# A change to a kernel

A Trainium2 kernel in Tile. Each change is traced through the code before it is run; then its result is given, and at the end why.

## The inputs

From the reference program:

~~~python
D_MODEL = 1024
BATCH = 1
SEQ = 256
DEPTH = 2
N_EVEN = (DEPTH + 1) // 2
N_ODD = DEPTH // 2
NSA_HEADS = 8
NSA_KV_HEADS = 2
NSA_GROUP = NSA_HEADS // NSA_KV_HEADS
NSA_HEAD_DIM = 64
CMP_BLOCK = 32
CMP_STRIDE = 16
SLC_BLOCK = 64
SLC_TOP_N = 16
SLC_LOCAL = 2
WINDOW = 512
Q_BLOCK = 128
FORCED_SCORE = 1e6
GDN_HEADS = 4
GDN_HEAD_DIM = 128
GDN_CONV = 4
GDN_CHUNK = 64
POOL_SIZES = (2, 4, 8, 16)
POOL_GROUP = D_MODEL // 4
D_FF = 2816
N_EXPERTS = 8
TOP_K = 2
D_FF_EXPERT = 3584
ROPE_THETA = 10000.0
LN_EPS = 1e-5
NORM_EPS = 1e-6
DN_ALPHA = (2 * DEPTH) ** 0.25
DN_BETA = (8 * DEPTH) ** -0.25
NSA_Q = NSA_HEADS * NSA_HEAD_DIM
NSA_KV = NSA_KV_HEADS * NSA_HEAD_DIM
NSA_GATES = 3 * NSA_HEADS
GDN_W = GDN_HEADS * GDN_HEAD_DIM
IN_SPLITS = (NSA_Q,) + (NSA_KV,) * 6 + (NSA_GATES,) + (GDN_W,) * 4 + (GDN_HEADS, GDN_HEADS)
D_IN = sum(IN_SPLITS)
D_MIX = NSA_Q + GDN_W
kernel_name = "hybrid_nsa_gdn_pool_moe"
F32 = jnp.float32
~~~

The reference program's inputs, by name, type and shape:

~~~text
x: float32 [1, 256, 1024]
ev_w_in: float32 [1, 1024, 3360]
ev_cmp_pe_k: float32 [1, 32, 64]
ev_cmp_w_k: float32 [1, 32, 64, 64]
ev_cmp_pe_v: float32 [1, 32, 64]
ev_cmp_w_v: float32 [1, 32, 64, 64]
ev_conv_w: float32 [1, 4, 1536]
ev_a_log: float32 [1, 4]
ev_dt_bias: float32 [1, 4]
ev_gdn_norm: float32 [1, 128]
ev_w_out: float32 [1, 1024, 1024]
ev_ln1_g: float32 [1, 1024]
ev_ln1_b: float32 [1, 1024]
ev_ffn_wg: float32 [1, 1024, 2816]
ev_ffn_wu: float32 [1, 1024, 2816]
ev_ffn_wd: float32 [1, 2816, 1024]
ev_ln2_g: float32 [1, 1024]
ev_ln2_b: float32 [1, 1024]
od_pool_w: float32 [1, 4, 256, 256]
od_pool_scale: float32 [1, 1024]
od_ln1_g: float32 [1, 1024]
od_ln1_b: float32 [1, 1024]
od_router_w: float32 [1, 1024, 8]
od_exp_wg: float32 [1, 8, 1024, 3584]
od_exp_wu: float32 [1, 8, 1024, 3584]
od_exp_wd: float32 [1, 8, 3584, 1024]
od_ln2_g: float32 [1, 1024]
od_ln2_b: float32 [1, 1024]
~~~

## The kernel

This version passes the check below. Parts that the changes do not touch are left out, as marked.

~~~python
import math
from contextlib import ExitStack, contextmanager
from types import SimpleNamespace
import numpy as np
import concourse.bass as bass
import concourse.tile as tile
from concourse import mybir
from concourse._compat import with_exitstack
F32 = mybir.dt.float32
F32R = mybir.dt.float32r
I32 = mybir.dt.int32
BF16 = mybir.dt.bfloat16
AF = mybir.ActivationFunctionType
OP = mybir.AluOpType
AX = mybir.AxisListType
PSUM = bass.MemoryType.PSUM
P = 128
S = 256
TT = S // P
D = 1024
KT = D // P
NH, NKV, HD = 8, 2, 64
NCMP, CSTRIDE = 15, 16
GH = 4
CH = 64
DFF = 2816
NE = 8
DFE = 3584
ALPHA = 4.0 ** 0.25
LN_EPS = 1e-5
NORM_EPS = 1e-6
RSQRT_SEED = 0x5F3759DF - (1 << 22) - (1 << 31)
BIG = 1e30
POOL_SIZES = (2, 4, 8, 16)
STG = 2048
HALF = STG // 2
FIRST = 600000
C = 96
ROUNDS = -(-S // C)
def _constants():
# ... lines 41 to 43 left out
    same = (col // CH) == (row // CH)
# ... lines 45 to 51 left out
    def table(pos):
        ang = (pos.astype(np.float32)[:, None] * inv[None, :]).astype(np.float32).astype(np.float64)
        c, s = np.cos(ang), np.sin(ang)
        return np.concatenate([c, c], 1), np.concatenate([-s, s], 1)
# ... lines 56 to 74 left out
    for b in (2, 4, 8, 16, 32):
        m = np.arange(HD) // b
        lv.append(((col // (2 * b)) == m[None, :]) & ((col // b) % 2 == 1))
    parts["lx"] = np.concatenate(lv, 1) * 1.0
    offs, mats, o = {}, [], 0
    for k, v in parts.items():
        offs[k] = (o, v.shape[1])
        o += v.shape[1]
        mats.append(np.broadcast_to(v, (P, v.shape[1])))
    consts = np.ascontiguousarray(np.concatenate(mats, 1).astype(np.float32))
    t = np.arange(S)
# ... lines 86 to 92 left out
CONSTS, OFFS, BANDS = _constants()
@with_exitstack
def hybrid_kernel(ctx, tc, consts, bands, x, ev_w_in, ev_cmp_pe_k, ev_cmp_w_k, ev_cmp_pe_v, ev_cmp_w_v, ev_conv_w,
                  ev_a_log, ev_dt_bias, ev_gdn_norm, ev_w_out, ev_ln1_g, ev_ln1_b, ev_ffn_wg, ev_ffn_wu,
                  ev_ffn_wd, ev_ln2_g, ev_ln2_b, od_pool_w, od_pool_scale, od_ln1_g, od_ln1_b, od_router_w,
                  od_exp_wg, od_exp_wu, od_exp_wd, od_ln2_g, od_ln2_b, out):
    nc = tc.nc
    V, A, T, DMA = nc.vector, nc.scalar, nc.tensor, nc.sync
    persist = ctx.enter_context(tc.tile_pool(name="persist", bufs=1))
    wpool = ctx.enter_context(tc.tile_pool(name="wpool", bufs=4))
    stage_a = ctx.enter_context(tc.tile_pool(name="stage_a", bufs=4))
    ps_tp = ctx.enter_context(tc.tile_pool(name="ps_tp", bufs=2, space=PSUM))
    gone = [0]
    @contextmanager
    def urgent(offset):
        with tc.high_priority(offset - gone[0]):
            first = tc.cur_priority
            yield
            gone[0] += tc.cur_priority - first
    stages = [(stage_a, 4)]
    ring = []
    def stage_tile():
        if not ring:
            for pool, n in stages:
                ring.extend([pool] * n)
        return ring.pop(0).tile([P, STG], F32, name="stg", tag="stg")
    def halves(t, b):
        return r3(t[:, :HALF], b), r3(t[:, HALF:], b)
    def bank(name, pool=None):
        return (pool or ps_mm).tile([P, 512], F32, name=name, tag="bank")
    def r3(ap, b):
        return ap.rearrange("p (a b) -> p a b", b=b)
    def wchunk(loads, b, after=None):
        st = stage_tile()
        width = sum(n for _, n in loads)
        o = 0
        a = None
        for src, n in loads:
            assert src.shape[0] == P
            k = src.shape[1]
            assert n == src.shape[2]
            a = k
            DMA.dma_start(out=r3(st[:, :k * b], b)[:, :, o:o + n], in_=src)
            o += n
        assert o == b
        parts = []
        step = max(1, a // 2) if a * b > HALF else a
        for a0 in range(0, a, step):
            n = step * b
            wh = wpool.tile([P, HALF], F32R, name="wh", tag="wh")
            wl = wpool.tile([P, HALF], F32R, name="wl", tag="wl", bufs=4)
            src = st[:, a0 * b:a0 * b + n]
            with tc.high_priority(100000):
                split(wh[:, :n], wl[:, :n], src, after)
            h3, l3 = r3(wh[:, :n], b), r3(wl[:, :n], b)
            parts += [(h3[:, i], l3[:, i]) for i in range(step)]
        return parts
    def split(hi, lo, src, after=None):
        if after is None:
            A.copy(out=hi, in_=src)
        else:
            A.activation(hi, src, AF.Copy, scale=after)
        V.tensor_tensor(out=lo, in0=src, in1=hi.bitcast(F32), op=OP.subtract)
    def mm3(acc, lh, ll, rh, rl, first, last):
        T.matmul(acc, lhsT=ll, rhs=rh, start=first, stop=False)
        T.matmul(acc, lhsT=lh, rhs=rl, start=False, stop=False)
        T.matmul(acc, lhsT=lh, rhs=rh, start=False, stop=last)
    def krows(w):
        return w.rearrange("(k p) n -> p k n", p=P)
    def bcast_rows(v, n):
        return bass.AP(tensor=v.tensor, offset=v.offset, ap=[[0, P], [1, n]])
    def rsqrt(pool, v, scale, eps, shape, tag):
        t = pool.tile(shape, F32, name=tag + "t", tag=tag + "t")
        y = pool.tile(shape, F32, name=tag + "y", tag=tag + "y")
        z = pool.tile(shape, F32, name=tag + "z", tag=tag + "z")
        V.tensor_scalar(t, v, 0.5 * scale, 0.5 * eps, op0=OP.mult, op1=OP.add)
        V.tensor_scalar(y.bitcast(I32), t.bitcast(I32), -0.5, float(RSQRT_SEED), op0=OP.mult, op1=OP.add)
        for _ in range(3):
            if shape[1] == 1:
                V.scalar_tensor_tensor(z, y, y, t, op0=OP.mult, op1=OP.mult)
            else:
                V.tensor_tensor(out=z, in0=y, in1=y, op=OP.mult)
                V.tensor_tensor(out=z, in0=z, in1=t, op=OP.mult)
            V.scalar_tensor_tensor(y, z, -1.5, y, op0=OP.add, op1=OP.mult)
        return y
    def residual_norm(pool, t, accs, g, b, tmp, alpha=ALPHA, y=None, sums=None, mid=None, then=None):
        r = xt[:, t, :] if y is None else y
        sm_ = pool.tile([P, 2], F32, name="lnsm", tag="lnsm") if sums is None else sums
        if sums is None:
            for nb in range(2):
                xs_ = r[:, nb * 512:(nb + 1) * 512]
                V.scalar_tensor_tensor(xs_, xs_, alpha, accs[nb], op0=OP.mult, op1=OP.add, accum_out=sm_[:, nb:nb + 1])
        V.tensor_scalar(sm_[:, 0:1], sm_[:, 0:1], sm_[:, 1:2], -1.0 / D, op0=OP.add, op1=OP.mult)
        junk = pool.tile([P, D], BF16, name="lnjk", tag="lnjk", bufs=1)
        vs = pool.tile([P, 1], F32, name="lnvs", tag="lnvs")
        A.activation(junk, r, AF.Square, bias=sm_[:, 0:1], accum_out=vs)
        V.scalar_tensor_tensor(tmp, r, sm_[:, 0:1], g, op0=OP.add, op1=OP.mult)
        if mid is not None:
            mid()
        rstd = rsqrt(pool, vs, 1.0 / D, LN_EPS, [P, 1], "lnr")
        if then is not None:
            then(rstd)
        for nb in range(2):
            hs_ = slice(nb * 512, (nb + 1) * 512)
            V.scalar_tensor_tensor(r[:, hs_], tmp[:, hs_], rstd, b[:, hs_], op0=OP.mult, op1=OP.add)
        return rstd
    def load_pair(v1, v2, t=None):
        t = stage_tile() if t is None else t
        DMA.dma_start(out=t[:, :D], in_=bcast_rows(v1, D))
        DMA.dma_start(out=t[:, D:], in_=bcast_rows(v2, D))
        return t[:, :D], t[:, D:]
    def load_vec(pool, v, tag, n=D):
        t = pool.tile([P, n], F32, name=tag, tag=tag)
        DMA.dma_start(out=t, in_=bcast_rows(v, n))
        return t
    NCON, NKEEP = consts.shape[1], OFFS["rc"][0]
    keep = persist.tile([P, NKEEP], F32, name="keep")
    DMA.dma_start(out=keep[:, :P], in_=consts[:, :P])
    xt = persist.tile([P, TT, D], F32, name="xt")
    xv = x[0].rearrange("(t p) d -> p t d", p=P)
    for t in range(TT):
        DMA.dma_start(out=xt[:, t, :], in_=xv[:, t, :])
    def cst(name, rows=P):
        o, n = OFFS[name]
        return keep[:rows, o:o + n] if o < NKEEP else con[:rows, o - NKEEP:o - NKEEP + n]
    ident = cst("ident")
    def transpose_x(src, hi, lo, t, f32=None):
        for g in range(KT // 4):
            tp = bank("xtp", ps_tp)
            for j in range(4):
                k = 4 * g + j
                T.transpose(tp[:, j * P:(j + 1) * P], src[:, k * P:(k + 1) * P], ident)
            v = r3(tp, P)
            sl = (slice(None), slice(4 * g, 4 * g + 4), slice(t * P, (t + 1) * P))
            if f32 is not None:
                A.copy(out=f32[:, 4 * g:4 * g + 4, :], in_=v)
            else:
                split(hi[sl], lo[sl], v)
    front = ExitStack()
    fps = ExitStack()
    ps_mm = fps.enter_context(tc.tile_pool(name="ps_fm", bufs=3, space=PSUM))
    ps_g = fps.enter_context(tc.tile_pool(name="ps_g", bufs=3, space=PSUM))
    fp = front.enter_context(tc.tile_pool(name="front", bufs=1, side="right"))
    fw = front.enter_context(tc.tile_pool(name="fwork", bufs=2, side="right"))
    con = fp.tile([P, NCON - NKEEP], F32, name="con")
    xh = fp.tile([P, KT, S], F32R, name="xh")
    xl = fp.tile([P, KT, S], F32R, name="xl")
    w_in = krows(ev_w_in[0])
    for t in range(TT):
        transpose_x(xt[:, t, :], xh, xl, t)
    gatew = wchunk([(w_in[:, :, 1280:1304], 24), (w_in[:, :, 3352:3360], 8)], 32)
    cwr = fp.tile([48, P], F32, name="cwr")
    DMA.dma_start(out=cwr, in_=ev_conv_w[0].rearrange("j (b p) -> (j b) p", p=P))
    dtb = load_vec(fp, ev_dt_bias[0], "dtb", GH)
    alog = load_vec(fp, ev_a_log[0], "alog", GH)
    kw = [wchunk([(w_in[:, :, 1816:2072], 256)], 256)]
    DMA.dma_start(out=con, in_=consts[:, NKEEP:])
    kw.append(wchunk([(w_in[:, :, 2072:2328], 256)], 256))
    gnorm = load_vec(fp, ev_gdn_norm[0], "gnorm", P)
    DMA.dma_start(out=keep[:, P:], in_=consts[:, P:NKEEP])
    pek = fp.tile([16, 2, P], F32, name="pek")
    DMA.dma_start(out=pek[:, 0], in_=ev_cmp_pe_k[0].rearrange("(a b) d -> a (b d)", b=2))
    DMA.dma_start(out=pek[:, 1], in_=ev_cmp_pe_v[0].rearrange("(a b) d -> a (b d)", b=2))
    tp = bank("cwt", ps_tp)
    T.transpose(tp[:, :48], cwr, cst("ident", 48)[:, :48])
    cw = fp.tile([P, 48], F32, name="cw")
    A.copy(out=cw, in_=tp[:, :48])
    h4 = [P, GH, P]
    sm = [P, TT, GH]
    def col4(ap):
        return ap[:, :, None].to_broadcast(h4)
    def row4(ap):
        return ap[:, None, :].to_broadcast(h4)
    def gt(name, t):
        return fp.tile(h4, F32, name=f"{name}{t}", tag=f"{name}{t}")
    def conv_proj(kind, loaded=None):
        ys = fp.tile([P, GH, S], F32, name="ys%d" % kind)
        for c in range(2):
            c0 = 1304 + kind * 512 + c * 256
            wc = loaded[c] if loaded else wchunk([(w_in[:, :, c0:c0 + 256], 256)], 256)
            for b in range(2):
                h = 2 * c + b
                bi = kind * 4 + h
                acc = bank("accg")[:, :S]
                for k in range(KT):
                    mm3(acc, wc[k][0][:, b * P:(b + 1) * P], wc[k][1][:, b * P:(b + 1) * P], xh[:, k, :], xl[:, k, :],
                        k == 0, k == KT - 1)
                y = ys[:, h, :]
                with tc.high_priority(100):
                    A.activation(y, acc, AF.Copy, scale=cw[:, 36 + bi:37 + bi])
                    for j, s in ((2, 1), (1, 2), (0, 3)):
                        V.scalar_tensor_tensor(y[:, s:], acc[:, :S - s], cw[:, j * 12 + bi:j * 12 + bi + 1], y[:, s:],
                                               op0=OP.mult, op1=OP.add)
        A.activation(ys, ys, AF.Silu)
        return ys
    tok, gd = {(i, t): gt("tok%d" % i, t) for i in (1, 2) for t in range(TT)}, {0: {}, 1: {}}
    E = SimpleNamespace()
    ss = fp.tile([P, 2, TT, GH], F32, name="ss")
    def tokens(kind, ys):
        for t in range(TT):
            tp = r3(bank("gtp", ps_g), P)
            for h in range(GH):
                T.transpose(tp[:, h, :], ys[:, h, t * P:(t + 1) * P], ident)
            if kind == 2:
                V.tensor_tensor(out=tok[2, t], in0=tp, in1=col4(E.betar[:, t, :]), op=OP.mult)
                continue
            for h in range(GH):
                jk = fw.tile([P, P], BF16, name="jk", tag="jk", bufs=1)
                A.activation(jk, tp[:, h, :], AF.Square, accum_out=ss[:, kind, t, h:h + 1])
            if kind == 1:
                A.copy(out=tok[1, t], in_=tp)
    acc = bank("accs")[:32, :S]
    for k in range(KT):
        mm3(acc, *gatew[k], xh[:, k, :], xl[:, k, :], k == 0, k == KT - 1)
    smT = fp.tile([32, S], F32, name="smT")
    A.copy(out=smT, in_=acc)
    tp = bank("smt", ps_tp)
    for t in range(TT):
        T.transpose(tp[:, t * 32:(t + 1) * 32], smT[:, t * P:(t + 1) * P], cst("ident", 32)[:, :32])
    small = fp.tile([P, TT, 32], F32, name="small")
    A.copy(out=small, in_=r3(tp[:, :64], 32))
    sg = fp.tile([P, TT, 28], F32, name="sg")
    beta = sg[:, :, 24:28]
    gg = fp.tile(sm, F32, name="gg")
    with tc.high_priority(300):
# ... lines 318 to 320 left out
        nea = fp.tile([P, GH], F32, name="nea")
        A.activation(nea, alog, AF.Exp)
        ad = fp.tile(sm, F32, name="ad")
        V.tensor_tensor(out=ad, in0=small[:, :, 28:32], in1=dtb[:, None, :].to_broadcast(sm), op=OP.add)
        u1 = fp.tile(sm, F32, name="u1")
        V.scalar_tensor_tensor(u1, ad, -1.0, ad, op0=OP.mult, op1=OP.max)
        A.activation(u1, u1, AF.Exp, scale=-1.0)
        w1 = fp.tile(sm, F32, name="w1")
        V.tensor_scalar(w1, u1, 1.0, None, op0=OP.add)
        lnw = fp.tile(sm, F32, name="lnw")
        A.activation(lnw, w1, AF.Ln)
        V.tensor_scalar(w1, w1, -1.0, None, op0=OP.add)
        z0 = fp.tile(sm, F32, name="z0")
# ... lines 334 to 345 left out
        gcl = fp.tile([P, TT, 8], F32, name="gcl")
# ... lines 347 to 349 left out
    for t in range(TT):
        gr = r3(bank("gr", ps_g), P)
        for h in range(GH):
            T.matmul(gr[:, h, :], lhsT=gg[:, t, h:h + 1].to_broadcast([P, P]), rhs=cst("ucum"), start=True,
                     stop=True)
# ... lines 355 to 360 left out
        A.activation(d2, d2, AF.Exp)
        egr.append(e)
        dec.append(d1)
        dect.append(d2)
    ekd = fp.tile(sm, F32, name="ekd")
    V.tensor_tensor(out=ekd, in0=gcl[:, :, 4:8], in1=gc, op=OP.subtract)
    A.activation(ekd, ekd, AF.Exp)
    beg = fp.tile(sm, F32, name="beg")
    A.activation(beg, gc, AF.Exp)
    ysk = conv_proj(1, kw)
    with tc.high_priority(600):
        tokens(1, ysk)
        betar2 = fp.tile(sm, F32, name="betar2")
# ... lines 374 to 376 left out
        for t in range(TT):
            g = gd[t]
            kk = r3(bank("kk", ps_g), P)
            lm = dec[t]
            for h in range(GH):
                kh = ysk[:, h, t * P:(t + 1) * P]
                T.matmul(kk[:, h, :], lhsT=kh, rhs=kh, start=True, stop=True)
                V.scalar_tensor_tensor(lm[:, h, :], kk[:, h, :], betar2[:, t, h:h + 1], lm[:, h, :],
                                       op0=OP.mult, op1=OP.mult)
            tp = r3(bank("ltp", ps_g), P)
            for h in range(GH):
                T.transpose(tp[:, h, :], lm[:, h, :], ident)
            lt = gt("lt", t)
# ... lines 390 to 394 left out
        def transposed(t):
            tp = r3(bank("ttp", ps_tp), P)
            for h in range(GH):
                T.transpose(tp[:, h, :], gd[t]["Tm"][:, h, :], ident)
            A.copy(out=gd[t]["Tt"], in_=tp)
        for t in range(TT):
            transposed(t)
        for lvl in range(5):
            b = 2 << lvl
            for t in range(TT):
                g = gd[t]
                left = g["Tm"].rearrange("p h (n s b) -> p h n s b", s=2, b=b)[:, :, :, 0, :]
                xp = r3(bank("xp", ps_g)[:, :GH * HD], HD)
                for h in range(GH):
                    T.matmul(xp[:, h, :], lhsT=g["lt"][:, h, :], rhs=left[:, h], start=True, stop=True)
                xs = fw.tile([P, GH, HD], F32, name="xs", tag="xs")
                V.tensor_tensor(out=xs, in0=xp,
                                in1=cst("lx")[:, None, lvl * HD:(lvl + 1) * HD].to_broadcast([P, GH, HD]), op=OP.mult)
                yp = r3(bank("yp", ps_g)[:, :GH * HD], HD)
                for h in range(GH):
                    T.matmul(yp[:, h, :], lhsT=g["Tt"][:, h, :], rhs=xs[:, h, :], start=True, stop=True)
                V.tensor_tensor(out=left, in0=left, in1=yp.rearrange("p h (n b) -> p h n b", b=b), op=OP.subtract)
                transposed(t)
    def rope(src, nh, ctab, stab, rows, dst):
        t1 = fw.tile([P, 8, HD], F32, name="rp1", tag="rp1", bufs=1)
        t2 = fw.tile([P, 8, HD], F32, name="rp2", tag="rp2", bufs=1)
        t1, t2 = t1[:rows, :nh], t2[:rows, :nh]
        hf = HD // 2
        cb = ctab[:, None, :].to_broadcast([rows, nh, HD])
        sb = stab[:, None, :].to_broadcast([rows, nh, HD])
        V.tensor_tensor(out=t1, in0=src, in1=cb, op=OP.mult)
        V.tensor_tensor(out=t2[:, :, :hf], in0=src[:, :, hf:], in1=sb[:, :, :hf], op=OP.mult)
        V.tensor_tensor(out=t2[:, :, hf:], in0=src[:, :, :hf], in1=sb[:, :, hf:], op=OP.mult)
        for d in dst:
            V.tensor_tensor(out=d, in0=t1, in1=t2, op=OP.add)
    def tok_proj(c0, width, name="accn"):
        accs = [bank(name) for _ in range(TT)]
        if width == 512:
            parts = [(w_in[:, 4 * c:4 * c + 4, c0:c0 + 512], 4 * c) for c in range(2)]
        else:
            parts = [(w_in[:, :, c0:c0 + width], 0)]
        for src, k0 in parts:
            wc = wchunk([(src, width)], width)
            for t in range(TT):
                for k in range(len(wc)):
                    kk_ = k0 + k
                    mm3(accs[t][:, :width], xh[:, kk_, t * P:(t + 1) * P], xl[:, kk_, t * P:(t + 1) * P],
                        *wc[k], kk_ == 0, kk_ == KT - 1)
        return accs
    rc, rs = r3(cst("rc"), HD), r3(cst("rs"), HD)
    qT = fp.tile([P, 4, S], F32, name="nqT")
    KTt = fp.tile([P, NKV, 2, S], F32, name="nkT")
    Vt = fp.tile([P, TT, 2, NKV, HD], F32, name="nV")
    kraw = fp.tile([P, TT, 2, P], F32, name="kraw")
    def keys(br):
        for t in range(TT):
            kd2 = fw.tile([P, NKV, 2, HD], F32, name="kd2", tag="kd2")
            rope(r3(kraw[:, t, br], HD), NKV, rc[:, t, :], rs[:, t, :], P, [kd2[:, :, 0, :], kd2[:, :, 1, :]])
            tp = bank("ktp")
            for kv in range(NKV):
                T.transpose(tp[:, kv * P:(kv + 1) * P], kd2[:, kv].rearrange("p a b -> p (a b)"), ident)
            A.copy(out=KTt[:, :, br, t * P:(t + 1) * P], in_=r3(tp[:, :256], P))
    def delta_q():
        E.ysq = conv_proj(0)
        with tc.high_priority(900):
            tokens(0, E.ysq)
            rn = rsqrt(fp, ss, 1.0, NORM_EPS, [P, 2, TT, GH], "l2")
            E.betar = fp.tile(sm, F32, name="betar")
            V.tensor_tensor(out=E.betar, in0=rn[:, 1], in1=beta, op=OP.mult)
            E.rnq = fp.tile(sm, F32, name="rnq")
            V.tensor_scalar(E.rnq, rn[:, 0], float(P) ** -0.5, None, op0=OP.mult)
            V.tensor_tensor(out=beg, in0=beg, in1=betar2, op=OP.mult)
    def delta_v():
        E.ysv = conv_proj(2)
    def delta_rule():
        with tc.high_priority(0):
            tokens(2, E.ysv)
            for t in range(TT):
# ... lines 473 to 477 left out
                wb = r3(bank("wb", ps_g), P)
                for h in range(GH):
                    T.matmul(wb[:, h, :], lhsT=kbg[:, h, :], rhs=g["Tt"][:, h, :], start=True, stop=True)
                wT = gt("lt", t)
                A.copy(out=wT, in_=wb)
                ub = r3(bank("ub", ps_g), P)
                for h in range(GH):
                    T.matmul(ub[:, h, :], lhsT=g["Tt"][:, h, :], rhs=vb[:, h, :], start=True, stop=True)
                u = gt("dec", t)
# ... lines 487 to 489 left out
                ib = r3(bank("ib", ps_g), P)
                for h in range(GH):
                    T.matmul(ib[:, h, :], lhsT=ysk[:, h, ts_], rhs=E.ysq[:, h, ts_], start=True, stop=True)
                itr = dect[t]
# ... lines 494 to 499 left out
            for t in range(TT):
# ... lines 501 to 503 left out
                for c in range(P // CH):
                    r = slice(c * CH, (c + 1) * CH)
                    if state is None:
                        V.tensor_copy(vn[r], g["u"][r])
                    else:
                        sp = r3(bank("sp", ps_g), P)
                        for h in range(GH):
                            T.matmul(sp[r, h, :], lhsT=g["wT"][:, h, r], rhs=state[:, h, :], start=True, stop=True)
                        V.tensor_tensor(out=vn[r], in0=g["u"][r], in1=sp[r], op=OP.subtract)
                    if t < TT - 1 or c < P // CH - 1:
                        kv = r3(bank("kv", ps_g), P)
                        for h in range(GH):
                            T.matmul(kv[:, h, :], lhsT=g["kd"][r, h, :], rhs=vn[r, h, :], start=True, stop=True)
                        nst = fw.tile(h4, F32, name="state", tag="state")
                        if state is None:
                            A.copy(out=nst, in_=kv)
                        else:
                            last = c * CH + CH - 1
                            for h in range(GH):
                                V.scalar_tensor_tensor(nst[:, h, :], state[:, h, :], egr[t][:, h, last:last + 1],
                                                       kv[:, h, :], op0=OP.mult, op1=OP.add)
                    for h in range(GH):
                        if state is not None:
                            T.matmul(ob[r, h, :], lhsT=g["qg"][:, h, r], rhs=state[:, h, :], start=True, stop=False)
# ... lines 528 to 531 left out
                A.copy(out=o, in_=ob)
                E.og.append(o)
    def z_gate():
        E.zt = fp.tile([P, TT, 512], F32, name="zt")
        accs = tok_proj(2840, 512, "accz")
        for t in range(TT):
            A.activation(E.zt[:, t, :], accs[t], AF.Silu)
            zz = r3(E.zt[:, t, :], P)
            V.tensor_tensor(out=zz, in0=zz, in1=row4(gnorm), op=OP.mult)
    def sparse_qkv():
        accs = tok_proj(512, 512)
        E.cds = {}
        for t in range(TT):
            for i in range(2):
                E.cds[t, i] = fw.tile([P, NKV, 2, HD], F32, name="cd", tag="cd", bufs=4)
                A.copy(out=E.cds[t, i], in_=r3(accs[t][:, i * P:(i + 1) * P], HD)[:, :, None, :].to_broadcast([P, NKV, 2, HD]))
            A.copy(out=kraw[:, t, 0], in_=accs[t][:, 256:384])
            A.copy(out=Vt[:, t, 0].rearrange("p a b -> p (a b)"), in_=accs[t][:, 384:512])
        accs = tok_proj(1024, 256)
        for t in range(TT):
            A.copy(out=kraw[:, t, 1], in_=accs[t][:, :P])
            A.copy(out=Vt[:, t, 1].rearrange("p a b -> p (a b)"), in_=accs[t][:, P:256])
        accs = tok_proj(0, 512)
        for t in range(TT):
            qr = fw.tile([P, NH, HD], F32, name="qr", tag="qr")
            rope(r3(accs[t], HD), NH, rc[:, t, :], rs[:, t, :], P, [qr])
            tp = r3(bank("qtp"), P)
            for j in range(4):
                T.transpose(tp[:, j, :], qr[:, 2 * j:2 * j + 2, :].rearrange("p a b -> p (a b)"), ident)
            A.copy(out=qT[:, :, t * P:(t + 1) * P], in_=tp)
    def sparse_keys():
        keys(0)
        keys(1)
        E.KC = fp.tile([P, 32], F32, name="KC")
        E.VC = fp.tile([P, 4, HD], F32, name="VC")
        for i, wsrc in enumerate((ev_cmp_w_k, ev_cmp_w_v)):
# ... lines 568 to 576 left out
            pe = fw.tile([P, 16], F32, name="pe", tag="pe")
            A.copy(out=pe, in_=pt[:, :16])
            tb = fw.tile([P, 16, NKV, 16], F32, name="tb", tag="qr")
# ... lines 580 to 592 left out
            if i == 0:
                kcd = fw.tile([32, 2, HD], F32, name="kcd", tag="kcd", bufs=1)
# ... lines 595 to 598 left out
            else:
                v32 = fw.tile([32, HD], F32, name="v32", tag="v32", bufs=1)
# ... lines 601 to 606 left out
    def delta_out():
        with tc.high_priority(30):
            so = fp.tile(sm, F32, name="so")
            for t in range(TT):
                for h in range(GH):
                    jk = fw.tile([P, P], BF16, name="jk", tag="jk", bufs=1)
# ... lines 613 to 615 left out
            for t in range(TT):
                zz = r3(E.zt[:, t, :], P)
                tp = r3(bank("otp", ps_g), P)
                for h in range(GH):
                    V.scalar_tensor_tensor(E.og[t][:, h, :], E.og[t][:, h, :], rn[:, t, h:h + 1], zz[:, h, :],
                                           op0=OP.mult, op1=OP.mult)
                    T.transpose(tp[:, h, :], E.og[t][:, h, :], ident)
                split(oth[:, 4:8, t * P:(t + 1) * P], otl[:, 4:8, t * P:(t + 1) * P], tp)
    E.gates = sg[:, :, 0:24].rearrange("p t (h c) -> p t h c", c=3)
    oth, otl = xh, xl
    def compressed():
        E.PCT = fp.tile([P, 2, S], F32, name="PCT")
        cneg, cval = r3(cst("cneg"), 16), r3(cst("cval"), 16)
        c8 = [P, NH, 16]
        for t in range(TT):
# ... lines 631 to 636 left out
            s1 = fw.tile(c8, F32, name="cs1", tag="cs1")
            m1 = fw.tile([P, NH], F32, name="cm1", tag="cm1")
# ... lines 639 to 645 left out
            d1 = fw.tile([P, NH], F32, name="cd1", tag="cd1")
# ... lines 647 to 650 left out
            pc = fw.tile([P, NH, 32], F32, name="pc", tag="pc")
# ... lines 652 to 662 left out
    def attend(pair):
# ... lines 664 to 666 left out
        for t in range(TT):
# ... lines 668 to 671 left out
            for hh, sb in enumerate(sbs):
                dg = sb[:, :, t * P:nk]
                V.tensor_tensor(out=dg, in0=dg, in1=causal[:, None, :].to_broadcast([P, 2, P]), op=OP.add)
                mx = fw.tile([P, 2], F32, name="nmx", tag="nmx", bufs=4)
                V.tensor_reduce(out=mx, in_=sb, axis=AX.X, op=OP.max)
                V.tensor_scalar(mx, mx, -(HD ** -0.5), None, op0=OP.mult)
                pr = fw.tile([P, 2, S], F32, name="npr", tag="npr", bufs=4)
                sm_ = fw.tile([P, 2], F32, name="nsm", tag="nsm", bufs=4)
# ... lines 680 to 688 left out
        for hh in range(2):
            for br in range(2):
                tp = bank("npt", ps_tp)
                for t in range(TT):
                    for kb in range(t + 1):
                        o = t * P if kb == 0 else S
                        T.transpose(tp[:, o:o + P], prs[hh, t][:, br, kb * P:(kb + 1) * P], ident)
                pts[hh, br] = fw.tile([P, 3 * P], F32, name="npT", tag="npT", bufs=4)
# ... lines 697 to 703 left out
            for hh, hp in enumerate(rows):
                T.matmul(ob[hp, P:S], lhsT=Vt[:, 1, br, kv, :], rhs=pts[hh, br][:, S:], start=False, stop=br == 1)
        split(oth[:, pair, :], otl[:, pair, :], ob)
    def ahead(section, offset):
        with tc.high_priority(offset):
            section()
    delta_q()
    ahead(sparse_qkv, 400)
    ahead(delta_v, 400)
    ahead(sparse_keys, 900)
    delta_rule()
    ahead(z_gate, 600)
    delta_out()
    ahead(compressed, 300)
    for pair in range(NH // 2):
        attend(pair)
    w_out = krows(ev_w_out[0])
    def out_half(c, nb, pool):
        wc = wchunk([(w_out[:, 4 * c:4 * c + 4, nb * 512:(nb + 1) * 512], 512)], 512)
        accs = []
        for t in range(TT):
            acc = bank("acco", pool)
            for k in range(4):
                kk_ = 4 * c + k
                mm3(acc, oth[:, kk_, t * P:(t + 1) * P], otl[:, kk_, t * P:(t + 1) * P], *wc[k], k == 0, k == 3)
            accs.append(acc)
        return accs
    for nb in range(2):
        for t, acc in enumerate(out_half(1, nb, (ps_g, ps_mm)[nb])):
            xs_ = xt[:, t, nb * 512:(nb + 1) * 512]
            V.scalar_tensor_tensor(xs_, xs_, ALPHA, acc, op0=OP.mult, op1=OP.add)
    g1, b1 = load_pair(ev_ln1_g[0], ev_ln1_b[0])
    wo = [wchunk([(w_out[:, 0:4, nb * 512:(nb + 1) * 512], 512)], 512) for nb in range(2)]
    accs = []
    for t in range(TT):
        for nb in range(2):
            acc = bank("acco", (ps_mm, ps_g)[t])
            for k in range(4):
                mm3(acc, oth[:, k, t * P:(t + 1) * P], otl[:, k, t * P:(t + 1) * P], *wo[nb][k], k == 0, k == 3)
            accs.append(acc)
    front.close()
    lnp = ctx.enter_context(tc.tile_pool(name="lnp", bufs=2))
    late = ctx.enter_context(tc.tile_pool(name="late", bufs=1))
    stage_b = ctx.enter_context(tc.tile_pool(name="stage_b", bufs=7))
    stages.append((stage_b, 7))
    NF = DFF // P
    ffn = ExitStack()
    mp = ctx.enter_context(tc.tile_pool(name="mp", bufs=1, side="right"))
    hid = [ffn.enter_context(tc.tile_pool(name="hid%d" % i, bufs=1, side="right")) for i in range(5)]
    def m_tile(i, name, dt=F32):
        return mp.tile([P, STG], dt, name=name, tag="m%d" % i)
    def h_tile(i, name, dt=F32):
        return hid[i].tile([P, STG], dt, name=name, tag="h")
    xh, xl = (r3(m_tile(i, "x1", F32R), S) for i in range(2))
    tmp = r3(h_tile(1, "tmp"), D)
    with tc.high_priority(FIRST):
        for t in range(TT):
            residual_norm(lnp, t, accs[2 * t:2 * t + 2], g1, b1, tmp[:, t], 1.0)
            transpose_x(xt[:, t, :], xh, xl, t)
    fps.close()
    ps_mm = ctx.enter_context(tc.tile_pool(name="ps_mm", bufs=6, space=PSUM))
    hh_, hl_ = [], []
    fg, fu, fd = krows(ev_ffn_wg[0]), krows(ev_ffn_wu[0]), krows(ev_ffn_wd[0])
    def swiglu_block(gacc, uacc, width, hi, lo, n=P):
        hs = late.tile([P, 512], F32, name="hs", tag="hs", bufs=2)
        hs = hs[:n, :width]
        A.activation(hs, gacc[:n, :width], AF.Silu)
        V.tensor_tensor(out=hs, in0=hs, in1=uacc[:n, :width], op=OP.mult)
        tp = bank("htp", ps_tp)
        for j in range(width // P):
            T.transpose(tp[:, j * n:(j + 1) * n], hs[:, j * P:(j + 1) * P], cst("ident", n)[:, :n])
        split(hi, lo, r3(tp[:, :width // P * n], n))
    for f0 in range(0, DFF, 512):
        width = min(512, DFF - f0)
        ac = {}
        for nm, wsrc in (("g", fg), ("u", fu)):
            for t in range(TT):
                ac[nm, t] = bank("acc" + nm)
            if width == 512:
                parts = [(wsrc[:, 4 * c:4 * c + 4, f0:f0 + 512], 4 * c) for c in range(2)]
            else:
                parts = [(wsrc[:, :, f0:f0 + width], 0)]
            if f0 == 0 and nm == "g":
                parts = [(sum((wchunk([(src, width)], width) for src, _ in parts), []), 0)]
            for src, k0 in parts:
                wc = src if f0 == 0 and nm == "g" else wchunk([(src, width)], width)
                for t in range(TT):
                    for k in range(len(wc)):
                        kk_ = k0 + k
                        mm3(ac[nm, t][:, :width], xh[:, kk_, t * P:(t + 1) * P], xl[:, kk_, t * P:(t + 1) * P],
                            *wc[k], kk_ == 0, kk_ == KT - 1)
        hbh, hbl = halves(m_tile(2, "hhl", F32R) if f0 == 2048 else h_tile((1, 2, 3, 4, 0, 0)[f0 // 512], "hhl", F32R), S)
        for t in range(TT):
            sl = (slice(None), slice(0, width // P), slice(t * P, (t + 1) * P))
# ... lines 798 to 800 left out
    def pool_weights():
        st = stage_tile()
        DMA.dma_start(out=r3(st, 256), in_=od_pool_w[0].rearrange("g (c p) d -> p (g c) d", p=P))
        sc = stage_tile()[:, :D]
        DMA.dma_start(out=sc, in_=bcast_rows(od_pool_scale[0], D))
        v = st.rearrange("p (g c d) -> p g c d", c=2, d=256)
        s4 = sc.rearrange("p (g d) -> p g d", d=256)[:, :, None, :].to_broadcast([P, 4, 2, 256])
        V.tensor_tensor(out=v, in0=v, in1=s4, op=OP.mult)
        split(xh, xl, r3(st, 256))
        return [(xh[:, i], xl[:, i]) for i in range(8)]
    accs = {(t, nb): bank("accd") for t in range(TT) for nb in range(2)}
    def down(t, f, w):
        for nb in range(2):
            hs_ = slice(nb * 512, (nb + 1) * 512)
            mm3(accs[t, nb], hh_[f][:, t * P:(t + 1) * P], hl_[f][:, t * P:(t + 1) * P], w[0][:, hs_], w[1][:, hs_],
                done[t] == 0, done[t] == NF - 1)
        done[t] += 1
    done = [0, 0]
    order = list(range(16, NF)) + list(range(16))
    for f in order[:-4:2]:
        wc = wchunk([(fd[:, f:f + 2, :], D)], D)
        for t in range(TT):
            for i in range(2):
                down(t, f + i, wc[i])
    wc = sum((wchunk([(fd[:, f:f + 2, :], D)], D) for f in order[-4::2]), [])
    for t in range(TT):
        for f, w in zip(order[-4:], wc):
# ... lines 828 to 833 left out
    def pool_mean(t):
        yh, yl = (r3(wpool.tile([P, HALF], F32R, name="y", tag=n), P) for n in ("wh", "wl"))
# ... lines 836 to 847 left out
    def pool_mix(yh, yl):
        accs = []
        for nb in range(2):
            acc = bank("accp")
            for g in range(2):
                for c in range(2):
                    k = 4 * nb + 2 * g + c
                    mm3(acc[:, g * 256:(g + 1) * 256], yh[:, k], yl[:, k],
                        *pwc[k], c == 0, c == 1)
            accs.append(acc)
        return accs
    rw = late.tile([P, KT, NE], F32, name="rw")
    DMA.dma_start(out=rw, in_=krows(od_router_w[0]))
    b8 = late.tile([P, TT * C], F32, name="b8", tag="oh")[:KT, :P]
    DMA.dma_start(out=b8, in_=od_ln1_b[0].rearrange("(k p) -> k p", p=P))
    tp = bank("b8t", ps_tp)
    T.transpose(tp[:, :KT], b8, cst("ident", KT)[:, :KT])
    bcol = late.tile([P, KT], F32, name="bcol")
    A.copy(out=bcol, in_=tp[:, :KT])
    tp = bank("brw", ps_tp)
    for k in range(KT):
        T.matmul(tp[:, :NE], lhsT=bcol[:, k:k + 1].to_broadcast([P, P]), rhs=rw[:, k, :], start=k == 0, stop=k == KT - 1)
    brw = late.tile([P, NE], F32, name="brw")
    A.copy(out=brw, in_=tp[:, :NE])
    cbf = late.tile([P, 2, P], BF16, name="cbf")
# ... lines 873 to 875 left out
    pcol = late.tile([P, 1], F32, name="pcol")
    number = late.tile([P, TT], BF16, name="number")
    junk = lnp.tile([P, D], BF16, name="lnjk", tag="lnjk", bufs=1)[:, :P]
# ... lines 879 to 881 left out
    means, mixed = [], []
    tmp = r3(h_tile(1, "tmp"), D)
    for t in range(TT):
        with urgent(FIRST):
            residual_norm(lnp, t, [accs[t, nb] for nb in range(2)], g2, b2, tmp[:, t])
            means.append(pool_mean(t))
    for t in range(TT):
        with urgent(FIRST):
            mixed.append(pool_mix(*means[t]))
    e3 = [P, TT, NE]
    lgs = late.tile(e3, F32, name="lgs")
    route = late.tile([P, 3, TT, NE], F32, name="route")
    rank, sel, gate = route[:, 0], route[:, 1], route[:, 2]
    selb = late.tile(e3, BF16, name="selb")
    tri = r3(cst("tri"), NE)
    for t in range(TT):
        with urgent(FIRST):
            lg = bank("lg")
            x2T = r3(wpool.tile([P, HALF], F32, name="x2T", tag="wh"), P)
            tmp = wpool.tile([P, D], F32, name="tmp3", tag="wl")
            def logits():
                transpose_x(tmp, None, None, t, f32=x2T)
                for k in range(KT):
                    T.matmul(lg[:, :NE], lhsT=x2T[:, k, :], rhs=rw[:, k, :], start=k == 0, stop=k == KT - 1)
            def choose(rstd):
                V.scalar_tensor_tensor(lgs[:, t, :], lg[:, :NE], rstd, brw, op0=OP.mult, op1=OP.add)
                li = lgs[:, t, None, :].to_broadcast([P, NE, NE])
                lj = lgs[:, t, :, None].to_broadcast([P, NE, NE])
                eq = late.tile([P, NE, NE], F32, name="eq", tag="eq", bufs=2)
                V.tensor_tensor(out=eq, in0=li, in1=lj, op=OP.is_equal)
                V.tensor_tensor(out=eq, in0=eq, in1=tri, op=OP.mult)
                gr_ = late.tile([P, NE, NE], F32, name="gr_", tag="gr_", bufs=2)
# ... lines 914 to 917 left out
                V.tensor_scalar(sel[:, t], sel[:, t], 1.5, None, op0=OP.is_lt)
            residual_norm(lnp, t, mixed[t], g3, b3, tmp, mid=logits, then=choose)
    with urgent(FIRST):
        rk = bank("rk")
# ... lines 922 to 927 left out
        after = late.tile([P, 1], F32, name="after")
        V.tensor_scalar(after, sel[:, 1, 0:1], 0.0, 1.0, op0=OP.mult, op1=OP.add)
    ffn.close()
    stage_c = [ctx.enter_context(tc.tile_pool(name="stage_c%d" % i, bufs=1, side="right")) for i in range(5)]
    stages += [(stage_c[i], 1) for i in (3, 4, 0, 1, 2)]
    rowbuf = r3(m_tile(0, "rowbuf"), D)
    ehl = m_tile(1, "ehl", F32R)
    eh, el = (r3(ehl[:, o:o + KT * C], C) for o in (0, KT * C))
    hbc = m_tile(2, "hbc", F32R)
    hbd = late.tile([P, 2, 4 * C], F32R, name="hbd")
    pairs = [(r3(h, C), r3(l, C)) for h, l in ((hbc[:, 0:4 * C], hbc[:, 4 * C:8 * C]), (hbc[:, 8 * C:12 * C], hbc[:, 12 * C:16 * C]),
                                               (hbc[:, 16 * C:20 * C], ehl[:, 2 * KT * C:2 * KT * C + 4 * C]), (hbd[:, 0], hbd[:, 1]))]
    turn = [0]
    def hpair():
        turn[0] = (turn[0] + 1) % 4
        return pairs[turn[0]]
    def bc(ap):
        return ap[:, :, None].to_broadcast(e3)
# ... lines 946 to 949 left out
    def slots(e, dt=F32):
        oh = late.tile([P, TT * C], F32, name="oh", tag="oh")
        oh = r3(oh if dt is F32 else oh[:, :C].bitcast(dt), C)
        for t in range(TT):
            V.tensor_scalar(oh[:, t, :], iota[:, :C], rank[:, t, e:e + 1], sel[:, t, e:e + 1], op0=OP.is_equal, op1=OP.mult)
        return oh
    def places(oh):
        tp = bank("ohT", ps_tp)
        for t in range(TT):
            T.transpose(tp[:C, t * P:(t + 1) * P], oh[:, t, :], ident)
        ot = late.tile([P, S], F32R, name="ot", tag="ot")[:C]
        A.copy(out=ot, in_=tp[:C, :S])
        return ot
    def gather(e):
        oh = slots(e)
        for half in range(2):
            gb = r3(bank("gb", ps_tp)[:, :4 * C], C)
            for j in range(4):
                k = 4 * half + j
                for t in range(TT):
                    T.matmul(gb[:, j, :], lhsT=xt[:, t, k * P:(k + 1) * P], rhs=oh[:, t, :],
                             start=t == 0, stop=t == TT - 1)
            split(eh[:, 4 * half:4 * half + 4, :], el[:, 4 * half:4 * half + 4, :], gb)
        return oh
    def fetch(e):
        ohb = slots(e, BF16)
        ix = bank("ix", ps_tp)[:C, 0:1]
        for t in range(TT):
            T.matmul(ix, lhsT=ohb[:, t, :], rhs=number[:, t:t + 1], start=t == 0, stop=t == TT - 1)
        idx = late.tile([P, 1], I32, name="idx", tag="idx")[:C]
        V.tensor_copy(idx, ix)
        nc.gpsimd.indirect_dma_start(out=rowbuf[:C, 0], out_offset=None, in_=xd,
                                     in_offset=bass.IndirectOffsetOnAxis(ap=idx, axis=0))
    def turned():
        for half in range(2):
            gb = bank("gb", ps_tp)
            for j in range(4):
                k = 4 * half + j
                T.transpose(gb[:, j * C:(j + 1) * C], rowbuf[:C, 0, k * P:(k + 1) * P], cst("ident", C)[:, :C])
            split(eh[:, 4 * half:4 * half + 4, :], el[:, 4 * half:4 * half + 4, :], r3(gb[:, :4 * C], C))
    BLOCKS = [(f0, min(1024, DFE - f0)) for f0 in range(0, DFE, 1024)]
    def expert(wg, wu, wd, ahead=None, after=None, during=None):
        dacc = []
        def up_block(b):
# ... lines 994 to 996 left out
            for nm, wsrc in (("g", wg), ("u", wu)):
                ac[nm] = [bank("acc" + nm)[:C] for _ in range(width // 512)]
                first = (after,) if after is not None and nm == "g" and b == 0 else ()
                for c in range(KT // nk):
                    wc = wchunk([(wsrc[:, nk * c:nk * c + nk, f0:f0 + width], width)], width, *first)
                    for k in range(nk):
                        kk_ = nk * c + k
                        for i, acc in enumerate(ac[nm]):
                            hs_ = slice(i * 512, (i + 1) * 512)
                            mm3(acc, eh[:, kk_, :], el[:, kk_, :], wc[k][0][:, hs_], wc[k][1][:, hs_],
                                kk_ == 0, kk_ == KT - 1)
            made = []
            for ga, ua in zip(ac["g"], ac["u"]):
                made.append(hpair())
                swiglu_block(ga, ua, 512, *made[-1], C)
            return made
        def down_block(b, made):
# ... lines 1014 to 1016 left out
            f0, width = BLOCKS[b][0] // P, BLOCKS[b][1] // P
            loads = [wd[:, f0 + f:f0 + f + 2, :] for f in range(0, width, 2)]
            wcs = [wchunk([(src, D)], D) for src in loads] if last else None
            for nbs in ([0], [1]) if last else ([0, 1],):
                for c, src in enumerate(loads):
                    wc = wcs[c] if last else wchunk([(src, D)], D)
                    for k in range(2):
                        hb, hc = made[(2 * c + k) // 4]
                        f = (2 * c + k) % 4
                        for nb in nbs:
                            hs_ = slice(nb * 512, (nb + 1) * 512)
                            mm3(dacc[nb], hb[:, f, :], hc[:, f, :], wc[k][0][:, hs_], wc[k][1][:, hs_],
                                b == 0 and c == 0 and k == 0, last and c == len(loads) - 1 and k == 1)
        prev = up_block(0)
        if during is not None:
# ... lines 1032 to 1042 left out
    def store(e, dacc):
        for nb in range(2):
            A.copy(out=rowbuf[:C, 1, nb * 512:(nb + 1) * 512], in_=dacc[nb])
        nc.gpsimd.dma_start(out=yd[1 + e * C:1 + (e + 1) * C, :], in_=rowbuf[:C, 1])
    def scatter(dacc, ot, gcol):
        for nb in range(2):
            yh_, yl_ = (hbc[:C, (2 * nb + i) * 512:(2 * nb + i + 1) * 512] for i in range(2))
            split(yh_, yl_, dacc[nb])
            for t in range(TT):
                sb = bank("scat", ps_tp)
                T.matmul(sb, lhsT=ot[:, t * P:(t + 1) * P], rhs=yl_, start=True, stop=False)
                T.matmul(sb, lhsT=ot[:, t * P:(t + 1) * P], rhs=yh_, start=False, stop=True)
                xs_ = yt[:, t, nb * 512:(nb + 1) * 512]
                V.scalar_tensor_tensor(xs_, sb, gcol[:, t:t + 1], xs_, op0=OP.mult, op1=OP.add,
                                       accum_out=sums[:, t, nb:nb + 1])
    eg, eu, ed = od_exp_wg[0], od_exp_wu[0], od_exp_wd[0]
    sums = late.tile([P, TT, 2], F32, name="sums")
# ... lines 1060 to 1063 left out
    nmax = late.tile([P, 1], I32, name="nmax")
    V.tensor_reduce(out=nmax, in_=rk[:, 16:24], axis=AX.X, op=OP.max)
    pick = late.tile([P, 2, TT, NE], F32, name="pick")
    twoi = late.tile([P, 2, TT], I32, name="twoi")
    gates = late.tile([P, 2, TT], F32, name="gates")
    def picks(made):
        m0 = late.tile([P, TT], F32, name="m0")
        late1 = late.tile([P, 2], F32, name="late1")
        V.tensor_scalar(late1[:, 0:1], el[:, KT - 1, 0:1].bitcast(F32), 0.0, 1.0, op0=OP.mult, op1=OP.add)
        V.tensor_scalar(late1[:, 1:2], late1[:, 0:1], float(C), None, op0=OP.mult)
        V.tensor_scalar(gate, lgs, late1[:, 0:1], None, op0=OP.mult)
# ... lines 1075 to 1084 left out
        two = late.tile([P, 2, TT], F32, name="two")
# ... lines 1086 to 1099 left out
    def collect():
        kept["yt"] = r3(m_tile(0, "yt"), D)
        stages.remove((stage_c[2], 1))
        ring[:] = [pool for pool in ring if pool is not stage_c[2]]
        kept["rows"] = r3(stage_c[2].tile([P, STG], F32, name="rows", tag="stg"), D)
        for i, rows in enumerate((kept["yt"], kept["rows"])):
            for t in range(TT):
                nc.gpsimd.indirect_dma_start(out=rows[:, t, :], out_offset=None, in_=yd,
                                             in_offset=bass.IndirectOffsetOnAxis(ap=twoi[:, i, t:t + 1], axis=0))
    def add_up(made):
        one = late.tile([P, 1], F32, name="one")
        V.tensor_scalar(one, made[0][0][:, 0, 0:1].bitcast(F32), 1.0, 1.0, op0=OP.max, op1=OP.min)
        V.tensor_scalar(gates, gates, one, None, op0=OP.mult)
        yb, rows = kept["yt"], kept["rows"]
        for t in range(TT):
            V.tensor_scalar(yb[:, t, :], yb[:, t, :], gates[:, 0, t:t + 1], None, op0=OP.mult)
            V.scalar_tensor_tensor(yb[:, t, :], rows[:, t, :], gates[:, 1, t:t + 1], yb[:, t, :], op0=OP.mult, op1=OP.add)
        for t in range(TT):
            V.scalar_tensor_tensor(yb[:, t, :], xt[:, t, :], ALPHA, yb[:, t, :], op0=OP.mult, op1=OP.add)
    for e in range(NE):
        end = e == NE - 1
        if end:
            collect()
        dacc = expert(krows(eg[e]), krows(eu[e]), krows(ed[e]), None if end else e + 1, after if e == 0 else None,
                      {0: picks, NE - 1: add_up}.get(e))
        if not end:
# ... lines 1126 to 1130 left out
    g4, b4 = load_pair(od_ln2_g[0], od_ln2_b[0], stage_c[0].tile([P, STG], F32, name="g4b4", tag="stg"))
    tmp4 = r3(stage_c[1].tile([P, STG], F32, name="tmp4", tag="stg"), D)
    most = nc.values_load(nmax[0:1, 0:1], min_val=0, max_val=S)
    with tc.If(most > C):
        ring.clear()
        stages[:] = [(stage_a, 4)]
        with tc.For_i(0, ROUNDS - 1, 1):
            V.tensor_scalar(rank, rank, -float(C), None, op0=OP.add)
            with tc.For_i(0, NE, 1) as i:
                def sub(w):
                    return w[bass.ds(i, 1)].rearrange("o (k p) n -> p (o k) n", p=P)
                ot = places(gather(0))
                scatter(expert(sub(eg), sub(eu), sub(ed)), ot, gate[:, :, 0])
                sh = late.tile([P, 3, TT, NE], F32, name="sh", tag="sh")
# ... lines 1145 to 1148 left out
    for t in range(TT):
        residual_norm(lnp, t, None, g4, b4, tmp4[:, t], y=yt[:, t, :], sums=sums[:, t, :])
        for nb in range(2):
            hs_ = slice(nb * 512, (nb + 1) * 512)
            DMA.dma_start(out=ov[:, t, hs_], in_=yt[:, t, hs_])
_INS = ['x', 'ev_w_in', 'ev_cmp_pe_k', 'ev_cmp_w_k', 'ev_cmp_pe_v', 'ev_cmp_w_v', 'ev_conv_w', 'ev_a_log',
# ... lines 1155 to 1157 left out
_OUTS = [((1, 256, 1024), 'float32')]
def kernel(**inputs):
# ... lines 1160 to 1166 left out
    for name, a in (("consts", CONSTS), ("bands", BANDS)):
        arrays[f"in_{name}_dram"] = a
        args.append(nc.dram_tensor(f"in_{name}_dram", a.shape, _mybir.dt.from_np(a.dtype), kind="ExternalInput").ap())
    for name in _INS:
        a = _np.ascontiguousarray(inputs[name])
        arrays[f"in_{name}_dram"] = a
        args.append(nc.dram_tensor(f"in_{name}_dram", a.shape, _mybir.dt.from_np(a.dtype), kind="ExternalInput").ap())
    for i, (shape, dtype) in enumerate(_OUTS):
        dt = _mybir.dt.from_np(_np.dtype(dtype))
        args.append(nc.dram_tensor(f"out_{i}_dram", shape, dt, kind="ExternalOutput").ap())
# ... lines 1177 to 1182 left out
~~~

## The check

Each version is built for the chip and then run in the instruction-level simulator with its race detector on. The run must end, and the outputs must be finite and agree with the reference within bounds. A version can fail by a data race, a semaphore race, a deadlock, NaN or inf, wrong values, a read of memory that it has not written, or a refusal by the build. The simulator fills memory that was never written with NaN and refuses most reads of bytes that still belong to an earlier tile. Tile gives a tile its slot at its first write; tiles of one tag take their slots in the order in which the code first writes them, while other ready work may be reordered; a deadlock over slots is found when the kernel is built.

## Change 1, to the kernel above

~~~diff
--- before.py
+++ after.py
@@ -122,7 +122,7 @@
         return (pool or ps_mm).tile([P, 512], F32, name=name, tag="bank")
     def r3(ap, b):
         return ap.rearrange("p (a b) -> p a b", b=b)
-    def wchunk(loads, b, after=None):
+    def wchunk(loads, b, after=None, homes=None):
         st = stage_tile()
         width = sum(n for _, n in loads)
         o = 0
@@ -139,8 +139,11 @@
         step = max(1, a // 2) if a * b > HALF else a
         for a0 in range(0, a, step):
             n = step * b
-            wh = wpool.tile([P, HALF], F32R, name="wh", tag="wh")
-            wl = wpool.tile([P, HALF], F32R, name="wl", tag="wl", bufs=4)
+            if homes:
+                wh, wl = homes.pop(0)
+            else:
+                wh = wpool.tile([P, HALF], F32R, name="wh", tag="wh")
+                wl = wpool.tile([P, HALF], F32R, name="wl", tag="wl", bufs=4)
             src = st[:, a0 * b:a0 * b + n]
             with tc.high_priority(100000):
                 split(wh[:, :n], wl[:, :n], src, after)
@@ -235,8 +238,8 @@
     fp = front.enter_context(tc.tile_pool(name="front", bufs=1, side="right"))
     fw = front.enter_context(tc.tile_pool(name="fwork", bufs=2, side="right"))
     con = fp.tile([P, NCON - NKEEP], F32, name="con")
-    xh = fp.tile([P, KT, S], F32R, name="xh")
-    xl = fp.tile([P, KT, S], F32R, name="xl")
+    xh = fp.tile([P, KT, S], F32R, name="xh", tag="xh")
+    xl = fp.tile([P, KT, S], F32R, name="xl", tag="xl")
     w_in = krows(ev_w_in[0])
     for t in range(TT):
         transpose_x(xt[:, t, :], xh, xl, t)
@@ -733,14 +736,16 @@
             xs_ = xt[:, t, nb * 512:(nb + 1) * 512]
             V.scalar_tensor_tensor(xs_, xs_, ALPHA, acc, op0=OP.mult, op1=OP.add)
     g1, b1 = load_pair(ev_ln1_g[0], ev_ln1_b[0])
-    wo = [wchunk([(w_out[:, 0:4, nb * 512:(nb + 1) * 512], 512)], 512) for nb in range(2)]
-    accs = []
+    woh, wol = (fp.tile([P, KT, S], F32R, name="wo" + n, tag=n).rearrange("p a b -> p (a b)") for n in ("xh", "xl"))
+    homes = [(woh[:, i * HALF:(i + 1) * HALF], wol[:, i * HALF:(i + 1) * HALF]) for i in range(2)]
+    wo = [wchunk([(w_out[:, 0:4, nb * 512:(nb + 1) * 512], 512)], 512, homes=homes) for nb in range(2)]
+    accs = {}
     for t in range(TT):
-        for nb in range(2):
+        for nb in ((0, 1), (1, 0))[t]:
             acc = bank("acco", (ps_mm, ps_g)[t])
             for k in range(4):
                 mm3(acc, oth[:, k, t * P:(t + 1) * P], otl[:, k, t * P:(t + 1) * P], *wo[nb][k], k == 0, k == 3)
-            accs.append(acc)
+            accs[t, nb] = acc
     front.close()
     lnp = ctx.enter_context(tc.tile_pool(name="lnp", bufs=2))
     late = ctx.enter_context(tc.tile_pool(name="late", bufs=1))
@@ -758,7 +763,7 @@
     tmp = r3(h_tile(1, "tmp"), D)
     with tc.high_priority(FIRST):
         for t in range(TT):
-            residual_norm(lnp, t, accs[2 * t:2 * t + 2], g1, b1, tmp[:, t], 1.0)
+            residual_norm(lnp, t, [accs[t, nb] for nb in range(2)], g1, b1, tmp[:, t], 1.0)
             transpose_x(xt[:, t, :], xh, xl, t)
     fps.close()
     ps_mm = ctx.enter_context(tc.tile_pool(name="ps_mm", bufs=6, space=PSUM))
~~~

### Trace

1. The diff, hunk by hunk.
 - `wchunk` gains `homes=None`. When the list is non-empty, `wh, wl = homes.pop(0)` replaces the two `wpool` tiles (tags `wh`, `wl`).
 - `xh` and `xl` in pool `fp` (`bufs=1`) get explicit tags `"xh"` and `"xl"`. Shape [P, 8, 256] F32R, 8192 bytes per partition each.
 - At the output projection, two new tiles `woxh` and `woxl` come from `fp` with the same tags `xh` and `xl`, flattened to [P, 2048]. `homes` holds two pairs of 1024-column halves. `wo` passes `homes=homes`.
 - `accs` becomes a dict keyed `(t, nb)`. For t=1 the order of nb is 1, 0. The banks still come from `ps_mm` for t=0 and `ps_g` for t=1.
 - `residual_norm` takes `[accs[t, nb] for nb in range(2)]`.

2. How many homes are taken? Each `wo` call loads `w_out[:, 0:4, ...]` with b=512, so a=4 and a*b=2048, more than HALF=1024. Then `step = max(1, 4 // 2)` = 2, a0 takes 0 and 2, and n=1024. The first call (nb=0) pops home 0 at a0=0 and home 1 at a0=2. The second call (nb=1) finds the list empty, which is false, so it takes two `wh` and two `wl` tiles from `wpool`. So `wo[0]` lies wholly in `woxh`/`woxl` and `wo[1]` in `wpool`. `stage_tile()` is called as before.

3. Are the operands legal? `woh[:, i * HALF:(i + 1) * HALF]` is a [P, 1024] F32R view in SBUF. `split` writes hi through `A.copy` and lo through `V.tensor_tensor` with `hi.bitcast(F32)`, the same dtypes as for the `wpool` tiles. `r3(wh[:, :n], b)` gives [P, 2, 512], and `h3[:, i]` gives a 512-column moving operand, one PSUM bank of output. Shape and dtype raise nothing.

4. Does the `accs` rewrite mix up results? For t=0 the keys are (0,0) and (0,1); for t=1 they are (1,1), then (1,0). The consumer reads (t,0), (t,1) for columns 0:512 and 512:1024. Each group starts with `k == 0` and stops with `k == 3` in its own tile. `wo[nb]` follows nb, so values match keys. Two tiles are asked of each of two 3-slot pools. This closes on the dict keys.

5. Do the new tiles need extra space? With the tag shared and `bufs=1`, `woxh` takes the one slot of `xh` and `woxl` the one slot of `xl`, both 8192 bytes. SBUF use does not grow. It does mean that a `wo` tile can have its slot only after the earlier tile of the tag is given up.

6. Who uses the earlier tile, and until when? The old `xh` is written by `transpose_x` and read by every projection (`conv_proj`, `tok_proj`, the gate matmuls). Then comes the line `oth, otl = xh, xl`. It makes no copy: `oth` is the same tile handle. `delta_out` writes `oth[:, 4:8, ...]` and `attend` ends in `split(oth[:, pair, :], otl[:, pair, :], ob)` for pairs 0 to 3. So the attention output for k=0..3 lives in that very slot, in the old tile.

7. Are those contents dead when `woxh` is first written? `out_half(1, ...)` reads kk_ = 4 to 7, and it comes earlier in the code. Rows 0 to 3 have not been read there. By matmuls they are read only in the new loop: `mm3(acc, oth[:, k, t * P:(t + 1) * P], otl[:, k, t * P:(t + 1) * P], *wo[nb][k], ...)` with k=0..3. So the old tiles are still needed by the very matmuls that use the new ones.

8. Could `oth` refer to something else by then? `xh, xl = (r3(m_tile(...)...` rebinds only the names `xh` and `xl`, and only after `front.close()`. `oth` is assigned once in the printed outer code. Parts of `attend` and `delta_out` are left out, but their printed `split(oth...)` lines write into the outer handle. A rebinding inside those functions would be local to them.

9. Run the first trip of the final loop, t=0 and nb=0, k=0. The matmul needs `oth[:, 0, 0:128]` (old tile `xh`), `otl[:, 0, 0:128]` (old tile `xl`) and `wo[0][0]`, which are columns 0:512 of `woxh` and `woxl`.
 - `wo[0][0]` is made by `A.copy(out=hi, in_=src)` and the subtract into `lo`. The copy is the first write of `woxh`, so it needs the slot of tag `xh`.
 - The only slot of tag `xh` is held by the old `xh`, whose release waits for all its accessors.
 - Among those accessors is this matmul, which reads `oth`. It cannot run until the copy has written `woxh`.
 The copy waits for the release, the release waits for the matmul, and the matmul waits for the copy. The `xl` tag has the same ring through `otl` and `woxl`.

10. Does another trip break the ring? At t=0, nb=1 the weights come from `wpool`, so those matmuls do not use the homes, but finishing them frees nothing alone. The last trip, t=1 nb=0, again reads `oth[:, k, 128:256]` together with `wo[0]`. Eight k-steps (two t, four k) each close the ring, so reordering ready work cannot help: no permitted order places the `oth` reads of nb=0 before the writes of `woxh`.

11. Could the `tc.high_priority(100000)` around `split` let the write go first? Priority only orders ready instructions. A tile without a free slot is not ready, and `bufs=1` gives no second slot. If the write did land early it would overwrite unread attention output, but the slot rule prevents that before it can occur.

12. Weighing. The shapes, the count of homes and the accumulator keys hold. The sharing of tags `xh` and `xl` does not: the new weights want the slot of the operand they are multiplied with. This is independent of timing, and the condition is met when the scheduler allocates slots, so the build should find a cycle before any simulated read or race. The forecast is a deadlock over slots at build.

Verdict before the run: it deadlocks (chance of passing: 3 in 100).

### Result

The version deadlocked.

~~~text
DeadlockException: Deadlock detected!
Tile woxh_2152 (needed by I-2156, InstTensorCopy from kernel.py::155) is waiting for a slot of tag 'xh' of pool 'front' (bufs=1); all of that tag's slots are held by xh_85.
Tile wh_2343 (needed by I-2345, InstTensorCopy from kernel.py::155) is waiting for a slot of tag 'wh' (without tag= or offset=, a tile's tag is its name) of pool 'wpool' (bufs=4); all of that tag's slots are held by wh_2162, wh_2166, wh_2333, wh_2337.
Tile stg_2435 (needed by I-2436, InstDMACopy from kernel.py::135) is waiting for a slot of tag 'stg' (without tag= or offset=, a tile's tag is its name) of pool 'stage_a' (bufs=4); all of that tag's slots are held by stg_2149, stg_2154, stg_2341, stg_2401.
If the tiles on a line above must be live at the same time, raise bufs= for their tag or give some of them another tag.
  line 1182, in kernel: with _tile.TileContext(nc, schedule_with_timeline_sim=True) as tc:
~~~

## Trying a fix

Steps 6, 7 and 9 found this fault: woxh_2152, needed by I-2156, wants the 'xh' slot of pool 'front' (bufs=1), held by xh_85, which is `oth`. The wh_2343 and stg_2435 lines are stalls behind it. The weights need four 1024-column homes whose last readers precede the output projection.

~~~diff
--- before.py
+++ after.py
@@ -737,6 +737,5 @@
             V.scalar_tensor_tensor(xs_, xs_, ALPHA, acc, op0=OP.mult, op1=OP.add)
     g1, b1 = load_pair(ev_ln1_g[0], ev_ln1_b[0])
-    woh, wol = (fp.tile([P, KT, S], F32R, name="wo" + n, tag=n).rearrange("p a b -> p (a b)") for n in ("xh", "xl"))
-    homes = [(woh[:, i * HALF:(i + 1) * HALF], wol[:, i * HALF:(i + 1) * HALF]) for i in range(2)]
+    homes = [tuple(fp.tile([P, HALF], F32R, name="wo" + n, tag=n) for n in pair) for pair in (("ys0", "ys1"), ("ys2", "zt"))]
     wo = [wchunk([(w_out[:, 0:4, nb * 512:(nb + 1) * 512], 512)], 512, homes=homes) for nb in range(2)]
     accs = {}
~~~

Tags `ys0`, `ys1`, `ys2` and `zt` each have one slot of 4096 bytes per partition, the size of a home, so space does not grow. Their printed readers lie in the delta sections, which need no `wo` weight, so releases can come before the four splits. The risk is a left-out line that reads one of them late or reuses its tag. The stalls on `wh` and `stg` should clear with the ring. Chance of passing: 90 in 100.

The patched version passed the check.

The run confirms that the build finds slots for the four homes and that the outputs agree; the patched version was not run on a chip. The patch cures the fault and keeps `wo[0]` out of `wpool`. It gives up some freedom: these splits now wait for the last readers of `ys0`, `ys1`, `ys2` and `zt`. "need four" is too strong: `if homes:` falls back to `wpool`, so fewer homes would do. "Their printed readers lie in the delta sections" is too narrow: `zt` is also read in `z_gate`, and `ysk`, the tile of tag `ys1`, in `tokens(1, ysk)` and the `kk` matmuls before `delta_q`; none of these needs a `wo` weight. That the left-out lines neither read one of the four tiles late nor reuse its tag in a harmful way rests on the pass, not on printed code. No run tested the changed nb order alone.

## Why change 1 failed

The rule, from the message and Tile's slot rule: tiles live at once cannot share one slot. `oth, otl = xh, xl` keeps the attention output in the old tiles, and each nb=0 matmul needs those and the new weights together.

Before the change all four chunks of hi and lo weights were in `wpool`, away from `oth`, and nothing else took the slots of `xh` and `xl`.

On a chip. The build stops while the instructions are being ordered, so no program exists and nothing reaches a chip.

The trace in hindsight. The forecast was right, by the right cause. Step 9 decided it, building on steps 6 and 7.

Step 10 holds in "finishing them frees nothing alone": the tiles of `wo[1]` are read again at t=1, so the t=0, nb=1 matmuls alone free no slot; both trips of nb=1 would free two `wh` and two `wl` tiles, though no slot of tag 'xh'. The message shows `wh_2162` and `wh_2166` still held, likely because acc (0,1) queues behind acc (0,0) in `ps_mm`.

The numbers recount: 8192 bytes per tile, two homes popped by the first call, eight k-steps.

Step 8 leaned partly on left-out lines of `attend` and `delta_out`; the result, naming `xh_85` as holder, and the pass of the patched version, which moves only the homes, bear it out. The trace named no second fault, and the patched version showed none.

To carry over. When a new tile needs a slot that an old tile of its tag holds, as it always does with bufs=1, follow every alias of the old tile, such as `oth = xh`, to its last use, and check that no use of the old tile waits, directly or through other instructions, for a write of the new one.
